# A change to a kernel

A Trainium2 kernel in raw Bass. Each change is traced through the code before it is run; then its result is given, and at the end why.

## The inputs

From the reference program:

~~~python
D_MODEL = 1024
BATCH = 1
SEQ = 1024
DEPTH = 1
HEAD_DIM = 64
A_HEADS = 8
B_HEADS = 8
IDX_HEADS = 8
IDX_DIM = 64
DILATED_PATTERNS = ((128, 1), (512, 4), (2048, 16))
TOPK_MAX = 256
D_A = A_HEADS * HEAD_DIM
D_B = B_HEADS * HEAD_DIM
D_FF = ((8 * D_MODEL + 767) // 768) * 256
ROPE_THETA = 10000.0
RMS_EPS = 1e-6
BLOCK = 128
ATTN_SCALE = HEAD_DIM ** -0.5
IDX_SCALE = (IDX_DIM ** -0.5) * (IDX_HEADS ** -0.5)
IN_SPLITS = (D_A, D_A, D_A, D_B, HEAD_DIM, HEAD_DIM, IDX_HEADS * IDX_DIM, IDX_DIM, IDX_HEADS, D_MODEL, D_MODEL)
IN_OFFSETS = tuple(int(o) for o in np.cumsum(IN_SPLITS)[:-1])
D_IN = int(sum(IN_SPLITS))
MLA_HEADS = 4
MLA_NOPE = 128
MLA_ROPE = 64
MLA_V = 128
Q_LORA = D_MODEL // 4
KV_LORA = D_MODEL // 8
MLA_QK = MLA_NOPE + MLA_ROPE
MLA_WIDTH = MLA_HEADS * MLA_V
DIFF_HEADS = 4
DIFF_D = 64
DIFF_V = 2 * DIFF_D
DIFF_QK_WIDTH = DIFF_HEADS * 2 * DIFF_D
DIFF_WIDTH = DIFF_HEADS * DIFF_V
MIX_WIDTH = MLA_WIDTH + DIFF_WIDTH
D_FF_2 = 4 * D_MODEL
def setup_inputs(seed=0):
    out = dict(first_inputs(seed))
    for name, value in second_inputs(seed + 1).items():
        if name != "x":
            out[name + "_2"] = value
    return out
def setup_inputs(seed=0):
    import zlib
    import numpy as np
    out = dict(_drawn_inputs(seed))
    spreads = {}
    factors = {'norm_mix': 4.861,
     'norm_ffn': 2.951,
     'attn_norm_w_2': 2.816,
     'q_a_norm_w_2': 8.0,
     'kv_a_norm_w_2': 8.0,
     'mla_q_norm_w_2': 8.0,
     'mla_k_norm_w_2': 8.0,
     'diff_q_norm_w_2': 5.674,
     'diff_k_norm_w_2': 6.226,
     'diff_out_norm_w_2': 41.178,
     'mlp_norm_w_2': 9.195}
    for name, (base, spread) in spreads.items():
        noise = np.random.default_rng([zlib.crc32(name.encode()), seed]).standard_normal(out[name].shape)
        drawn = base * np.exp(spread * noise) if base else spread * noise
        out[name] = __import__('jax').numpy.asarray(drawn.astype(out[name].dtype))
    for name, factor in factors.items():
        out[name] = (out[name] * factor).astype(out[name].dtype)
    return out
~~~

## The kernel

This version passes the check below. Parts that the changes do not touch are left out, as marked.

~~~python
from contextlib import ExitStack
import math
import numpy as np
import concourse.bass as bass
from concourse import mybir
F32 = mybir.dt.float32
F32R = mybir.dt.float32r
I32 = mybir.dt.int32
ACT = mybir.ActivationFunctionType
ALU = mybir.AluOpType
AX = mybir.AxisListType
P = 128
T = 1024
D = 1024
QT = T // P
DC = D // P
HALF = 512
CH = P * DC
# ... lines 19 to 58 left out
        self.sem, self.known, self.count = sem, known, 0
    def mark(self, *key, by=1):
        self.count += by
        self.known[key] = self.count
        return self.sem, by
    def at(self, *key):
        return self.sem, self.known.get(key, 1) if self.known is not None else 1
# ... lines 66 to 75 left out
def _emit(nc, ctx, known, a):
    base0 = (nc.sbuf_base + 63) // 64 * 64
    def at(name, offset, shape, dt=F32):
        return nc.alloc_sbuf_tensor_at(name, shape, dt, offset=base0 + offset)
    K = 1024
    G1, G2, WB, M0, X0, R0 = 0, 64 * K, 128 * K, 152 * K, 152 * K + 7424, 184 * K + 7424
    g1h, g1l = at("g1_hi", G1, [P, DC, T], F32R), at("g1_lo", G1 + 32 * K, [P, DC, T], F32R)
    g2h, g2l = at("g2_hi", G2, [P, DC, T], F32R), at("g2_lo", G2 + 32 * K, [P, DC, T], F32R)
    w_raw = [at(f"w_raw{s}", WB + 4 * K * s, [P, CH]) for s in range(2)]
    w_hi = [at(f"w_hi{s}", WB + 8 * K + 4 * K * s, [P, CH], F32R) for s in range(2)]
    w_lo = [at(f"w_lo{s}", WB + 16 * K + 4 * K * s, [P, CH], F32R) for s in range(2)]
    r_rep = at("r_rep", M0, [P, T])
# ... lines 88 to 102 left out
    xres = at("x_res", X0, [P, DC, T])
# ... lines 104 to 133 left out
    ta, tb = at("t_a", R0, [P, T]), at("t_b", R0 + 4 * K, [P, T])
    NB = {"x": X0, "r": R0, "y": X0 + 16 * K}
    nb = {k: {"sq": [at(f"sq_{k}{s}", o + 4 * K * s, [P, T]) for s in range(2)],
# ... lines 137 to 156 left out
    mqr = [at(f"mqr{p}", G1 + o * K, [P, T]) for p, o in enumerate((32, 56))]
    krz, qrt, qrl = (at(n, G1 + 40 * K, [P, T], dt) for n, dt in (("kr_z", F32), ("q_rope", F32), ("q_rope_lo", F32R)))
    sqn = at("sqn", G1 + 48 * K, [P, T])
    ssq = at("ss_q", G1 + 56 * K, [P, T])
    mrt, sskv = at("mrt", G1 + 52 * K, [P, T]), at("ss_kv", G1 + 52 * K, [P, T])
# ... lines 162 to 168 left out
    yst = [at(f"yst{s}", R0 + 4 * K * s, [P, QT, P]) for s in range(2)]
    B11, T1, B21, B22, T2, T4, T3 = range(7)
    A11, S1, A12, S4, S2, A22, S3 = range(7)
    B_AT = {B11: G2, T1: G2 + 8 * K, B21: G2 + 16 * K, T2: G2 + 24 * K, B22: G1, T4: G1 + 8 * K, T3: G1 + 16 * K}
# ... lines 173 to 179 stand in the diff
        return [[at(f"a_{n}{p}{q}", o[q] + d * K, [P, HALF], dt) for q in range(7)]
                for n, d, dt in (("hi", 0, F32R), ("lo", 2, F32R), ("raw", 2, F32))]
    a_ops = [a_slots(p) for p in range(2)]
    s2t = at("s2_raw", R0 + 12 * K, [P, HALF])
    READ_AT = {2: 1, 4: 2, 3: 3, 6: 5, 5: 7}
    big = [ctx.enter_context(nc.psum_tensor(f"big{s}", [P, T], F32)) for s in range(2)]
    tbank = [ctx.enter_context(nc.psum_tensor(f"tbank{s}", [P, HALF], F32)) for s in range(2)]
    obank = [ctx.enter_context(nc.psum_tensor(f"obank{s}", [P, HALF], F32)) for s in range(2)]
# ... lines 188 to 193 left out
    a_spill = dram("a_spill", [4 * DC, P, T])
    def sig(name):
        return Signal(ctx.enter_context(nc.semaphore(name)), known.setdefault(name, {}))
    w_in_dma = [sig(f"w_loaded{s}") for s in range(2)]
    s_whi, s_wlo = sig("w_hi_done"), sig("w_lo_done")
    s_big = sig("big_done")
    s_rel = sig("big_released")
# ... lines 201 to 228 left out
    s_yh, s_yl = sig("y_hi"), sig("y_lo")
    s_mm, s_msq = sig("max_prepared"), sig("head_squares")
    s_hn = sig("head_normed")
    s_mhi, s_mlq, s_mlk, s_mlo = sig("head_hi"), sig("query_lo"), sig("key_lo"), sig("query_rope_lo_placed")
    s_ptu = sig("pt_used")
    s_bf, s_bh, s_blo = sig("block_formed"), sig("block_hi"), sig("block_lo")
    s_ur = [sig(f"up_weights_loaded{n}") for n in range(2)]
    s_as, s_ah, s_al = sig("weight_sum"), sig("weight_block_hi"), sig("weight_block_lo")
    s_st = sig("product_done")
    s_ar, s_dr = sig("product_read_act"), sig("product_read_dve")
    s_fn, s_si, s_xlo = sig("act_formed"), sig("silu_done"), sig("act_lo")
    s_asp = [sig(f"act_spilled{n}") for n in range(2)]
    s_rl = [sig(f"act_loaded{n}") for n in range(DC)]
    s_xres, s_fin = sig("x_reloaded"), sig("lambda_ready")
    w_in, w_in2 = a["w_in"][0], a["w_in_2"][0]
    def cols(w, c0, n=P, k0=0, kn=None):
        kn = w.shape[0] if kn is None else kn
        return w[k0:k0 + kn, c0:c0 + n].rearrange("(k p) m -> p k m", p=P)
    def raw(s, k, m, o=0):
        return w_raw[s][:, o:o + k * m].rearrange("p (k m) -> p k m", k=k)
    pieces = {}
    def std(name, w, c0, k0=0, kn=None):
        kn_ = w.shape[0] if kn is None else kn
        pieces[name] = lambda s: [(raw(s, kn_ // P, P), cols(w, c0, P, k0, kn_))]
    def mixed(name, w, parts):
        pieces[name] = lambda s: [(raw(s, DC, P)[:, :, m0:m0 + n], cols(w, c0, n)) for m0, c0, n in parts]
# ... lines 255 to 278 left out
    OUT_OF = {"mlp1": "out", "mlp2": "out2"}
# ... lines 280 to 308 left out
    add = lambda *x: S.append(x)
# ... lines 310 to 383 left out
    def attend(units, filler, late, before=None):
# ... lines 385 to 429 left out
        for part in range(2):
# ... lines 431 to 454 left out
    for tiles, after in zip(batches[1:], ranks[1:]):
# ... lines 456 to 541 left out
        if stage in ("rope", "lin"):
            return x[0]
        if stage in ("kiwi", "kbvb", "uqr"):
# ... lines 545 to 549 left out
        if stage in ("up", "mh", "out"):
# ... lines 551 to 556 left out
        elif stage in ("mlp1", "mlp2"):
# ... lines 558 to 567 left out
    def last_outs(stage):
        return [W["out%s%d" % ("" if stage == "mlp1" else "2_", j)] for j in (DC - 2, DC - 1)]
# ... lines 570 to 573 left out
    def block_source(q, raw0, raw1):
        return {A11: raw0[:, 0:HALF], A12: raw0[:, HALF:T], A22: raw1[:, HALF:T], S2: s2t[:, :]}.get(q)
    def slot_free(stage, q, n):
        if n:
            return s_st.sem, s_st.base(stage) + 7 * (n - 1) + q + 1
        w = last_outs(stage)
        return s_big.at("w", w[0]) if q < 2 else (s_big.at("w", w[1]) if q < 4 else s_big.at("ss", "ffn" if stage == "mlp1" else "mlp2"))
# ... lines 581 to 617 left out
    def score_key(s, ti, part=-1):
# ... lines 619 to 621 left out
    def tgroups(st):
        last = st["tiles"][1] if st["causal"] else QT - 1
# ... lines 624 to 649 left out
    def nb_of(key):
        if key in ("q_a", "kv_a"):
            return nb["y"]
        if key == "attn2":
            return nb["f"]
        return nb["x" if key == "mix" else "r"]
# ... lines 656 to 659 left out
    def head_norm(which, h):
        n, m = nb["y" if h else "f"], 0 if which == "dq" else 1
        return n["sq"][m], n["rt"] if h else nb["f"]["ss"]
    def ss_of(key):
# ... lines 664 to 670 stand in the diff
    def load_bias(sp, h):
        sp.wait_ge(*s_brep.at(3))
        rows = b_spill[h][127:127 + P * (2 * T - 1)].rearrange("(p m) -> p m", p=P)
        sp.dma_start(dbias[h % 2][:, :], rows[:, 0:SPAN]).then_inc(*s_bl[h % 2].mark(h, by=16))
# ... lines 675 to 682 left out
    def _(pe):
        tn, on, pn = [0], [0], [0]
        holder, used, turn = [None, None], [0, 0], [0]
        job = {}
        def finished(b):
            turn[0] += 1
            used[b] = turn[0]
        def take(key, by):
            b = 1 - job["bank"] if job and job["bank"] is not None else (0 if used[0] <= used[1] else 1)
            if holder[b] is not None:
                last, reader = holder[b]
                pe.wait_ge(*reader.at(*last))
# ... lines 695 to 725 left out
        def weight_job(name, key, m, terms, by=s_rel, end=True):
# ... lines 727 to 739 left out
        def full_product(key, by, terms, ready=None):
# ... lines 741 to 771 left out
        for stage, *x in S:
# ... lines 773 to 823 left out
            elif stage == "v_t":
                name, = x
                src = vf if name[0] == "v" else (dvf if name[0] == "d" else mvf)
# ... lines 827 to 874 left out
            elif stage == "pv":
                s, part = x
# ... lines 877 to 880 left out
                groups = tgroups(st)
# ... lines 882 to 940 left out
            elif stage in BLOCKED:
                one = stage == "mlp1"
                out_stage, key, NJ = OUT_OF[stage], "ffn" if one else "mlp2", n_jobs(stage)
                ah, al, _ = a_ops[last_outs(stage)[1] % 2]
                st0 = s_st.loop(stage, total=7 * NJ)
                al0, ar0, dr0 = s_al.base(stage), s_ar.base(stage), s_dr.base(stage)
                p0 = 0 if used[0] <= used[1] else 1
                banks = [tbank[0][:, :], tbank[1][:, :], obank[0][:, :], obank[1][:, :], big[p0][:, 0:HALF], big[p0][:, HALF:T], big[1 - p0][:, 0:HALF]]
                def block_product(q, at_job):
                    pe.wait_ge(s_al.sem, at_job(7, al0 + q + 1))
# ... lines 951 to 957 left out
                for q in range(7):
# ... lines 959 to 961 left out
                    if q == 6:
                        last, reader = holder[1 - p0]
                        pe.wait_ge(*reader.at(*last))
                    block_product(q, lambda m, c: c)
                    if q == 0:
                        sum_of_squares(key)
                        assert pair[("ss", key)] == p0
                with pe.Fori(1, NJ, 1) as i:
                    for q in range(7):
                        if q < 2:
                            pe.wait_ge(s_ar.sem, i * 2 + (ar0 + q - 1))
# ... lines 973 to 980 stand in the diff
                    b1 = s_big.loop(stage, "down", gi, total=DC)
                    r1 = s_rel.base(stage, "down", gi)
                    with pe.Fori(0, DC // 2, 1) as i:
                        for u in range(2):
# ... lines 985 to 992 stand in the diff
                        s_big.known[("w", w1 + n)] = b1 + n + 1
                        s_big.known[(stage, "down", gi, n)] = b1 + n + 1
                for n in range(DC):
                    s_big.known[(stage, n)] = b1 + n + 1
# ... lines 997 to 1002 stand in the diff
                groups = groups1 if one else groups2
                pe.wait_ge(*s_nl.at("ffn" if one else "mlp2", DC - 1))
                for key, by in holder:
                    pe.wait_ge(*by.at(*key))
                p0 = 0 if used[0] <= used[1] else 1
                for gi, (f0, fn) in enumerate(groups):
                    w0 = W[f"gate{f0}" if one else f"up2_{f0}"]
                    n_up = 2 * fn if one else fn
                    last = gi == len(groups) - 1
                    b0 = s_big.loop(stage, "up", gi, total=n_up)
                    r0 = s_rel.base(stage, "up", gi)
                    with pe.Fori(0, n_up // 2, 1) as i:
                        for u in range(2):
                            pe.wait_ge(s_wlo.sem, i * 2 + (w0 + u + 1))
                            pe.wait_ge(s_rel.sem, i * 2 + (r0 + u - 1))
                            passes(big[(p0 + u) % 2], P, (w0 + u) % 2, chunk_terms(g2h, g2l)).then_inc(s_big.sem, 1)
# ... lines 1019 to 1025 left out
                    with pe.Fori(0, n_down // 2, 1) as i:
                        for u in range(2):
# ... lines 1028 to 1030 left out
                            passes(big[(p0 + u) % 2], P, (w1 + u) % 2, chunk_terms(g1h, g1l, fn, ready=ready)).then_inc(s_big.sem, 1)
# ... lines 1032 to 1073 left out
    def _(act):
        tn, pn, rn = [0], [0], [0]
        pt_log = []
        def split(w):
# ... lines 1078 to 1082 left out
            act.activation(w_hi[w % 2][:, :], w_raw[w % 2][:, :], ACT.Copy).then_inc(*s_whi.mark(w))
        def norm(key, j, xj, ready, gain, dest, free=(), scale=1.0):
# ... lines 1085 to 1089 left out
            last = key in ("ffn", "mlp2") and j == DC - 1
            for part in ("square", "hi") if last else ("hi", "square"):
                if part == "hi" and dest is not None:
                    act.activation(dest, xj, ACT.Copy, scale=gains[:, g:g + 1]).then_inc(*s_nh.mark(key, j))
                if part == "square":
                    if j >= 2:
                        act.wait_ge(*s_ss.at(key, j - 2))
# ... lines 1097 to 1103 stand in the diff
            else:
                act.wait_ge(*s_as.at(stage, q, n))
            act.wait_ge(*slot_free(stage, q, n))
            act.activation(ah[q][:, :], az[q][:, :] if src is None else src, ACT.Copy).then_inc(*s_ah.mark(stage, q, n))
        def read_bank(key, dest, width, free=()):
            act.wait_ge(*s_tb.at(*key))
            for f in free:
                act.wait_ge(*f)
            src = tbank[tn[0] % 2][:, 0:width]
            if len(dest.shape) == 3:
                src = src.rearrange("p (i m) -> p i m", i=dest.shape[1])
            act.activation(dest, src, ACT.Copy).then_inc(*s_te.mark(*key))
            tn[0] += 1
        def root(key, mean, dest, free=(), final=None):
            final = dest if final is None else final
# ... lines 1119 to 1126 left out
            act.activation(final, dest, ACT.Exp, scale=-0.5).then_inc(*s_r.mark(*key))
# ... lines 1128 to 1153 left out
        for stage, *x in S:
# ... lines 1155 to 1236 left out
            elif stage == "pv":
                s, part = x
# ... lines 1239 to 1263 left out
            elif stage == "up":
# ... lines 1265 to 1269 left out
                act.activation(g1h[:, j, :], ta[:, :], ACT.Copy).then_inc(*s_mgh.mark("m", j))
            elif stage in blocked_outs:
# ... lines 1272 to 1275 left out
                def square():
                    if j >= 2:
                        act.wait_ge(*s_ss.at(key, j - 2))
                    act.activation(nb_of(key)["sq"][j % 2][:, :], xres[:, j, :], ACT.Square).then_inc(*s_sq.mark(key, j))
# ... lines 1280 to 1311 left out
            elif stage in BLOCKED:
                one = stage == "mlp1"
                out_stage, NJ = OUT_OF[stage], n_jobs(stage)
                if one:
                    act.preload_act_table(ACT.Silu)
                groups = groups1 if one else groups2
                st0 = s_st.base(stage)
                s_ar.loop(stage, total=0)
                w1 = first_down(stage)
                def read(m, q, dest, scale=1.0):
                    act.wait_ge(s_st.sem, st0 + 7 * m + q + 1)
                    act.activation(dest, tbank[q][:, :], ACT.Copy, scale=scale).then_inc(*s_ar.mark(stage, m, q))
                def act_hi(gi, k):
                    gh, gl = down_buffers(stage, gi)
                    f = (groups[gi][0] + k)
# ... lines 1327 to 1340 stand in the diff
                        for q in (S2, A22):
                            weight_hi(stage, q, 0)
                        act.wait_ge(*s_bf.at(out_stage, T3))
# ... lines 1344 to 1350 stand in the diff
                        split(w1)
                        for k in range(2):
                            act_hi(0, k)
# ... lines 1354 to 1357 left out
                    if ahead:
                        for q in (S4, S2):
                            weight_hi(stage, q, m + 1)
                    else:
                        for k in range(4, 6):
                            act_hi(0, k)
                    if ahead:
# ... lines 1365 to 1371 stand in the diff
                    act_hi(0, k)
                for gi in range(len(groups)):
                    for j in range(DC):
                        if gi or j:
                            split(w1 + DC * gi + j + 1)
                        if gi + 1 < len(groups) and j < groups[gi + 1][1]:
                            act_hi(gi + 1, j)
                        if gi == len(groups) - 1 and one:
                            norm("final", j, xres[:, j, :], s_rel.at("mlp1", j), "final", None)
                            g = GAINS["final"][0] + j
                            norm("attn2", j, xres[:, j, :], s_rel.at("mlp1", j), "both", g2h[:, j, :],
                                 scale=gains[:, g:g + 1])
            elif stage in ("out", "out2"):
                j, = x
                norm("ffn" if stage == "out" else "mlp2", j, xres[:, j, :], s_rel.at(stage, j),
                     "ffn" if stage == "out" else "mlp2", g2h[:, j, :])
            elif stage in ("mlp1", "mlp2"):
# ... lines 1389 to 1391 left out
                for gi, (f0, fn) in enumerate(groups1 if one else groups2):
                    last = gi == len(groups1 if one else groups2) - 1
# ... lines 1394 to 1401 left out
                    with act.Fori(0, n_up // 2, 1) as i:
                        for u in range(2):
# ... lines 1404 to 1406 left out
                            act.activation(w_hi[sl][:, :], w_raw[sl][:, :], ACT.Copy).then_inc(s_whi.sem, 1)
                            if one and u == 0:
                                act.wait_ge(s_rel.sem, i * 2 + (r0 + 1))
                                act.activation(tsil[:, :], tg[:, :], ACT.Silu).then_inc(s_sg.sem, 1)
# ... lines 1411 to 1426 left out
                    else:
                        l1 = [w_in_dma[s].base("before", w1) for s in range(2)]
                        s_whi.count += DC
                        with act.Fori(0, DC // 2, 1) as i:
                            for u in range(2):
# ... lines 1432 to 1434 left out
                                act.activation(w_hi[sl][:, :], w_raw[sl][:, :], ACT.Copy).then_inc(s_whi.sem, 1)
# ... lines 1436 to 1449 left out
            elif stage == "dnorm":
                which, h = x
                _, rt = head_norm(which, h)
# ... lines 1453 to 1497 left out
    def _(dve):
# ... lines 1499 to 1502 left out
        on = [0]
# ... lines 1504 to 1557 left out
        for stage, *x in S:
# ... lines 1559 to 1778 left out
            elif stage == "nm":
# ... lines 1780 to 1788 left out
                for ti, i, _ in lanes(st, unit)[0:1]:
                    nk = keys(st, i)
                    c = 4 * (n % 2) + 2 * ti
                    p0 = st["prob"][0][n % 2][:, ti, 0:nk]
                    dve.wait_ge(*s_ex.at(*s, ti, maps - 1))
                    step(dve.reciprocal(rc[:, c:c + maps], sm[:, c:c + maps]), "rc", s, ti)
                    if maps == 1:
                        dve.tensor_scalar(p0, p0, rc[:, c:c + 1], None, ALU.mult).then_inc(*s_nrm.mark(s, ti))
# ... lines 1797 to 1802 left out
            elif stage == "oc":
# ... lines 1804 to 1811 left out
                else:
                    dve.tensor_copy(st["y"], obank[on[0] % 2][:, 0:2 * P]).then_inc(*s_oe.mark(s))
                on[0] += 1
            elif stage in ("ysplit", "y2split"):
                for j in x or range(DC):
                    if stage == "y2split":
                        src, hi, lo, key = (ym[:, j, :] if j < 4 else yd[:, j - 4, :]), g1h[:, j, :], g1l[:, j, :], ("y2", j)
                    else:
                        src, hi, lo, key = (ya[:, j, :] if j < 4 else yb[:, j - 4, :]), g2h[:, j, :], g2l[:, j, :], (j,)
                    dve.wait_ge(*s_yh.at(*key))
                    dve.tensor_tensor(lo, src, hi.bitcast(F32), ALU.subtract).then_inc(*s_yl.mark(*key))
            elif stage == "up":
# ... lines 1824 to 1829 left out
                dve.tensor_tensor(ta[:, :], ta[:, :], tb[:, :], ALU.add).then_inc(*s_mg.mark(j))
                dve.wait_ge(*s_mg.at(j))
            elif stage in ("out", "out2"):
# ... lines 1833 to 1836 left out
                dve.tensor_tensor(xres[:, j, :], big[pair[(stage, j)]][:, :], xres[:, j, :], ALU.add).then_inc(*s_rel.mark(stage, j))
                dve.wait_ge(*s_rel.at(stage, j))
                if stage not in blocked_outs:
                    norm_lo(key, j, xres[:, j, :], key, g2h[:, j, :], g2l[:, j, :])
                else:
                    block_operands(stage, key, j)
            elif stage in BLOCKED:
                one = stage == "mlp1"
                out_stage, NJ = OUT_OF[stage], n_jobs(stage)
                groups = groups1 if one else groups2
                p0 = pair[(stage, "p0")]
                st0 = s_st.base(stage)
                s_dr.loop(stage, total=0)
                def block_lo(q):
                    dve.wait_ge(*(s_bh.at(out_stage, q, 3) if q == T2 else s_bh.at(out_stage, q)))
# ... lines 1852 to 1858 stand in the diff
                    if isinstance(other, int):
                        dve.wait_ge(s_st.sem, st0 + 7 * m + other + 1)
                    dve.tensor_tensor(dest, one_, banks[other] if isinstance(other, int) else other, op).then_inc(*s_dr.mark(stage, m, what))
                def act_lo(gi, k):
                    gh, gl = down_buffers(stage, gi)
                    f = groups[gi][0] + k
# ... lines 1865 to 1888 stand in the diff
                    if final:
                        for k in range(2):
                            act_lo(0, k)
# ... lines 1892 to 1899 stand in the diff
                            act_lo(0, k)
# ... lines 1901 to 1913 stand in the diff
                        if gi + 1 < len(groups) and j < groups[gi + 1][1]:
                            act_lo(gi + 1, j)
# ... lines 1916 to 1923 stand in the diff
                            norm_lo("attn2", j, xres[:, j, :], "both", g2h[:, j, :], g2l[:, j, :])
            elif stage in ("mlp1", "mlp2"):
                one = stage == "mlp1"
                for gi, (f0, fn) in enumerate(groups1 if one else groups2):
                    last = gi == len(groups1 if one else groups2) - 1
                    p0 = pair[(stage, "p0", gi)]
# ... lines 1930 to 1933 left out
                    if one:
                        with dve.Fori(0, fn, 1) as i:
                            dve.wait_ge(s_big.sem, i * 2 + (b0 + 1))
                            dve.wait_ge(s_sg.sem, i + g0)
                            dve.tensor_tensor(tg[:, :], big[p0][:, :], r_rep[:, :], ALU.mult).then_inc(s_rel.sem, 1)
# ... lines 1939 to 1941 left out
                            dve.tensor_tensor(tact[:, :], big[1 - p0][:, :], tsil[:, :], ALU.mult).then_inc(s_rel.sem, 1)
                    else:
                        v0 = s_dv.loop(stage, gi, total=n_up)
                        with dve.Fori(0, n_up // 2, 1) as i:
                            for u in range(2):
                                dve.wait_ge(s_big.sem, i * 2 + (b0 + u + 1))
                                dve.wait_ge(s_dv.sem, i * 2 + (v0 + u))
                                dve.tensor_tensor(tg[:, :], big[(p0 + u) % 2][:, :], r_rep[:, :], ALU.mult).then_inc(s_rel.sem, 1)
# ... lines 1950 to 1977 left out
            elif stage in ("dnorm", "donorm"):
# ... lines 1979 to 1985 left out
                rt = head_norm(which, h)[1] if stage == "dnorm" else nb["y"]["rt"]
# ... lines 1987 to 1996 left out
            elif stage == "mn2":
# ... lines 1998 to 2000 left out
                if which == "q":
# ... lines 2002 to 2005 left out
                    src, dest, weight, root_ = mqr[h // 2][r, :], qrt[r, :], gains[r, g:g + 1], mrt[r, :]
                else:
                    src, dest, weight, root_ = krb[:, :], rkz[h % 2][:, :], gains[:, g:g + 1], mrt[:, :]
# ... lines 2009 to 2014 left out
            elif stage == "mn3" and x[0] == "k":
                h = x[1]
                dve.wait_ge(*s_mhi.at("k", "rope", h))
                dve.tensor_tensor(rkl[h % 2][:, :], rkz[h % 2][:, :], rk[h % 2][:, :].bitcast(F32), ALU.subtract).then_inc(*s_mlk.mark("k", h))
                dve.wait_ge(*s_mhi.at("k", h))
                dve.tensor_tensor(knl[h % 2][:, :], kz[h % 2][:, :], knh[h % 2][:, :].bitcast(F32), ALU.subtract).then_inc(*s_mlk.mark("kr", h))
# ... lines 2021 to 2027 left out
    def _(pool):
        def split(w):
# ... lines 2030 to 2033 left out
            pool.tensor_tensor(w_lo[s][:, :], w_raw[s][:, :], w_hi[s][:, :].bitcast(F32), ALU.subtract).then_inc(*s_wlo.mark(w))
        def weight_sum(stage, n, q, a, b, op, *waits):
            for w in waits:
                pool.wait_ge(*w)
            dest = s2t if q == S2 else a_ops[last_outs(stage)[1] % 2][2][q]
# ... lines 2039 to 2066 stand in the diff
                return
            n = nb_of(key)
            pool.wait_ge(*s_sq.at(key, j))
            sq = n["sq"][j % 2][:, :]
# ... lines 2071 to 2088 left out
        for stage, *x in S:
# ... lines 2090 to 2095 left out
            elif stage == "gate" or (stage == "lin" and x[0][:2] == "va"):
                z, name = (gst(x[0]) if stage == "gate" else vf), chunk_of(stage, x)
                pool.wait_ge(*s_arel.at(name))
                pool.tensor_tensor(z[:, :], z[:, :], r_rep[:, :], ALU.mult).then_inc(*s_gt.mark(name))
# ... lines 2100 to 2112 left out
            elif stage == "mn3" and x[0] == "q":
# ... lines 2114 to 2117 left out
                pool.tensor_tensor(qrl[r, :], qrt[r, :], rq[h % 2][r, :].bitcast(F32), ALU.subtract).then_inc(*s_mlq.mark("rope", h))
                pool.wait_ge(*s_mhi.at("q", h))
                pool.wait_ge(*s_mlq.at("rope", h))
                pool.tensor_tensor(qnl[h % 2][:, :], qz[h % 2][:, :], qnh[h % 2][:, :].bitcast(F32), ALU.subtract).then_inc(*s_mlq.mark("q", h))
            elif stage == "up":
                j, = x
                pool.wait_ge(*s_mgh.at("m", j))
                pool.tensor_tensor(g1l[:, j, :], ta[:, :], g1h[:, j, :].bitcast(F32), ALU.subtract).then_inc(*s_mgl.mark("m", j))
# ... lines 2126 to 2132 left out
            elif stage in BLOCKED:
                NJ, w1 = n_jobs(stage), first_down(stage)
# ... lines 2135 to 2140 left out
                pool.wait_ge(s_st.sem, st0 + 7 * (NJ - 1) + 2)
# ... lines 2142 to 2154 left out
            elif stage in ("mlp1", "mlp2"):
                one = stage == "mlp1"
                for gi, (f0, fn) in enumerate(groups1 if one else groups2):
                    last = gi == len(groups1 if one else groups2) - 1
# ... lines 2159 to 2198 left out
    def _(sp):
# ... lines 2200 to 2207 left out
        def column(name, col, rows, src, n=1, done=s_cst[3]):
# ... lines 2209 to 2250 left out
        for stage, *x in S:
# ... lines 2252 to 2284 left out
            elif stage == "ysplit":
# ... lines 2286 to 2292 left out
                sp.dma_start(xres[:, :, :], x_spill.rearrange("j p t -> p j t")).then_inc(*s_xres.mark("out", by=16))
# ... lines 2294 to 2299 left out
            elif stage in BLOCKED:
                one = stage == "mlp1"
                NJ, w1 = n_jobs(stage), first_down(stage)
# ... lines 2303 to 2332 stand in the diff
                for k in range(groups[0][1]):
                    if k % 2 == 0:
                        sp.wait_ge(s_st.sem, st0 + 7 * (NJ - 1) + (1, 2, 3, 5)[k // 2])
                    reload(0, k)
                spill(NJ - 1)
                for gi in range(len(groups)):
                    for j in range(DC):
                        load(w1 + DC * gi + j + 2)
                        if gi + 1 < len(groups) and j < groups[gi + 1][1]:
                            if gi and j == 0:
                                sp.wait_ge(*s_big.at(stage, "down", gi - 1, DC - 1))
                            elif j == 0:
                                for n in (NJ - 2, NJ - 1):
                                    sp.wait_ge(*s_asp[n % 2].at(stage, n))
                                sp.wait_ge(s_st.sem, st0 + 7 * NJ)
                            reload(gi + 1, j)
            elif stage in ("mlp1", "mlp2"):
                one = stage == "mlp1"
                for gi, (f0, fn) in enumerate(groups1 if one else groups2):
# ... lines 2352 to 2357 left out
                    with sp.Fori(skip, n_up // 2, 1) as i:
                        for u in range(2):
                            sp.wait_ge(s_wlo.sem, i * 2 + (w0 + u - 1))
                            f = (i + f0) * P if one else (i * 2 + (f0 + u)) * P
                            src = ups[u].rearrange("(k p) m -> p k m", p=P)[:, :, bass.ds(f, P)]
                            sp.dma_start(raw((w0 + u) % 2, DC, P), src).then_inc(w_in_dma[(w0 + u) % 2].sem, 16)
# ... lines 2364 to 2368 left out
                    down = a["w_down"][0] if one else a["w_down_2"][0]
                    with sp.Fori(0, DC // 2, 1) as i:
                        for u in range(2):
                            sp.wait_ge(s_wlo.sem, i * 2 + (w1 + u - 1))
                            src = down[P * f0:P * (f0 + fn), :].rearrange("(k p) m -> p k m", p=P)[:, :, bass.ds((i * 2 + u) * P, P)]
                            sp.dma_start(raw((w1 + u) % 2, fn, P), src).then_inc(w_in_dma[(w1 + u) % 2].sem, 16)
# ... lines 2375 to 2382 left out
            elif stage == "x1":
                j, = x
                sp.wait_ge(*s_hn.at("x1", j))
                sp.dma_start(x_spill[j], xres[:, j, :]).then_inc(*s_sp[j % 2].mark("x1", j, by=16))
# ... lines 2387 to 2403 left out
            elif stage == "y2split" and x[0] == Y2_ORDER[-1]:
# ... lines 2405 to 2407 left out
                sp.dma_start(xres[:, :, :], x_spill.rearrange("j p t -> p j t")).then_inc(*s_xres.mark("out2", by=16))
# ... lines 2409 to 2432 left out
~~~

## The check

Each version is built for the chip and then run in the instruction-level simulator with its race detector on. The run must end, and the outputs must be finite and agree with the reference within bounds. A version can fail by a data race, a semaphore race, a deadlock, NaN or inf, wrong values, a read of memory that it has not written, or a refusal by the build. The simulator fills memory that was never written with NaN and refuses most reads of bytes that still belong to an earlier tile. The race detector takes semaphore waits and drains, with what follows from them, as order. Queue order serves between TensorE's matmuls and transposes, except in the row-tile case below; on another engine it does not order a compute instruction's write after an earlier compute instruction's read, whatever the distance. It also counts as data races, when nothing orders them, two engines on one PSUM bank and 32-partition quadrant, reads included; two matmuls from different row tiles of one tiling mode into one bank and quadrant; and two Pool instructions in which different Q7 cores both read or both write the same 16 partitions, the cores being counted from each operand's start partition. A wait on an engine's compute instruction covers its earlier compute instructions. Most reads of SBUF or PSUM bytes last written under another tensor's name are refused, padding included.

## Change 1, to the kernel above

~~~diff
--- before.py
+++ after.py
@@ -173,7 +173,8 @@
     bh = [at(f"b_hi{q}", B_AT[q], [P, 4, HALF], F32R) for q in range(7)]
     bl = [at(f"b_lo{q}", B_AT[q] + 32 * K, [P, 4, HALF], F32R) for q in range(7)]
     bz = [at(f"b_raw{q}", B_AT[q] + 32 * K, [P, 4, HALF]) for q in range(7)]
-    crow = [[at(f"c{s}{r}", G1 + (24 + 32 * s + 4 * r) * K, [P, T]) for r in range(2)] for s in range(2)]
+    crow = [at(f"c{r}", G1 + (24 + 4 * r) * K, [P, T]) for r in range(2)]
+    u_raw = [w_raw, [at(f"u_raw{t}", G1 + (56 + 4 * t) * K, [P, CH]) for t in range(2)]]
     def a_slots(p):
         o = [WB + (8 + 4 * (1 - p)) * K, WB + (16 + 4 * (1 - p)) * K, WB + (8 + 4 * p) * K, WB + (16 + 4 * p) * K,
              R0, R0 + 4 * K, R0 + 8 * K]
@@ -664,7 +665,7 @@
         return {"kv_a": sskv, "q_a": ssq}.get(key) or nb_of(key)["ss"]
     def root_of(key):
         if {"ffn": "mlp1", "mlp2": "mlp2"}.get(key) in BLOCKED:
-            return nb["f"]["rt"]
+            return crow[1]
         return nb_of(key)["rt"]
     def r_of(key):
         return {"kv_a": rkv, "final": r_fin}.get(key, r_rep)
@@ -973,8 +974,7 @@
                         else:
                             pe.wait_ge(s_dr.sem, i * 7 + (dr0 - 7 + READ_AT[q]))
                         block_product(q, lambda m, c: i * m + c)
-                for b in range(2):
-                    finished(p0 if b == 0 else 1 - p0)
+                p0 = 1 - p0
                 for gi, (f0, fn) in enumerate(groups1 if one else groups2):
                     gh, gl = down_buffers(stage, gi)
                     w1 = first_down(stage) + DC * gi
@@ -985,8 +985,7 @@
                             pe.wait_ge(s_wlo.sem, i * 2 + (w1 + u + 1))
                             pe.wait_ge(s_rel.sem, i * 2 + (r1 + u - 1))
                             if gi == 0:
-                                pe.wait_ge(s_dr.sem, dr0 + 7 * NJ)
-                                pe.wait_ge(s_ar.sem, ar0 + 2 * NJ)
+                                pe.wait_ge(s_dr.sem, dr0 + 7 * (NJ - 1) + (7 if u else READ_AT[6]))
                             ready = (lambda k: s_xlo.at(stage, f0 + k)) if u == 0 else (lambda k: None)
                             passes(big[(p0 + u) % 2], P, (w1 + u) % 2, chunk_terms(gh, gl, fn, ready=ready)).then_inc(s_big.sem, 1)
                     for n in range(DC):
@@ -997,6 +996,7 @@
                     pair[(stage, n)] = (p0 + n) % 2
                     holder[(p0 + n) % 2] = ((stage, n), s_rel)
                     finished((p0 + n) % 2)
+                pe.wait_ge(s_ar.sem, ar0 + 2 * NJ)
                 pair[(stage, "p0")] = p0
             elif stage in ("mlp1", "mlp2"):
                 one = stage == "mlp1"
@@ -1097,7 +1097,7 @@
                     act.activation(n["sq"][j % 2][:, :], xj, ACT.Square, scale=scale).then_inc(*s_sq.mark(key, j))
         def weight_hi(stage, q, n):
             ah, _, az = a_ops[last_outs(stage)[1] % 2]
-            src = block_source(q, *w_raw)
+            src = block_source(q, *u_raw[n % 2])
             if q in (A11, A12, A22):
                 for t in range(2):
                     act.wait_ge(*s_ur[t].at(stage, n))
@@ -1327,14 +1327,16 @@
                     act.wait_ge(*s_rl[k].at(stage, f))
                     act.activation(gh[:, k, :], gl[:, k, :].bitcast(F32), ACT.Copy).then_inc(*s_mgh.mark(stage, f))
                 for m in range(NJ):
-                    c = crow[m % 2]
                     ahead = m + 1 < NJ
-                    if m >= 2:
-                        act.wait_ge(*s_asp[m % 2].at(stage, m - 2))
-                    if m == 1:
+                    if m and ahead:
+                        weight_hi(stage, A11, m + 1)
+                        weight_hi(stage, S1, m + 1)
+                    if m:
+                        act.wait_ge(*s_asp[(m - 1) % 2].at(stage, m - 1))
+                    else:
                         act.wait_ge(*s_r.at("ss", "ffn" if one else "mlp2"))
-                    read(m, 0, c[1][:, 0:HALF])
-                    read(m, 1, c[1][:, HALF:T], -1.0)
+                    read(m, 0, crow[1][:, 0:HALF])
+                    read(m, 1, crow[1][:, HALF:T], -1.0)
                     if m == 0:
                         act.wait_ge(*s_bf.at(out_stage, T4))
                         act.activation(bh[T4][:, :, :], bz[T4][:, :, :], ACT.Copy).then_inc(*s_bh.mark(out_stage, T4))
@@ -1344,7 +1346,7 @@
                         act.activation(bh[T3][:, :, :], bz[T3][:, :, :], ACT.Copy).then_inc(*s_bh.mark(out_stage, T3))
                         weight_hi(stage, S3, 0)
                     if ahead:
-                        for q in (A11, S1, A12):
+                        for q in (A11, S1, A12) if m == 0 else (A12,):
                             weight_hi(stage, q, m + 1)
                     else:
                         act.wait_ge(s_st.sem, st0 + 7 * m + 1)
@@ -1365,7 +1367,7 @@
                         weight_hi(stage, A22, m + 1)
                     if one:
                         act.wait_ge(*s_fn.at(stage, m, 0))
-                        act.activation(c[0][:, :], c[0][:, :], ACT.Silu).then_inc(*s_si.mark(stage, m))
+                        act.activation(crow[0][:, :], crow[0][:, :], ACT.Silu).then_inc(*s_si.mark(stage, m))
                     if ahead:
                         weight_hi(stage, S3, m + 1)
                 for k in range(6, groups[0][1]):
@@ -1852,7 +1854,8 @@
                     dve.wait_ge(*s_bf.at(out_stage, T3))
                     dve.tensor_tensor(bl[q][:, :, :], bz[q][:, :, :], bh[q][:, :, :].bitcast(F32),
                                       ALU.subtract).then_inc(*s_blo.mark(out_stage, q))
-                banks = {2: obank[0][:, :], 3: obank[1][:, :], 4: big[p0][:, 0:HALF], 5: big[p0][:, HALF:T], 6: big[1 - p0][:, 0:HALF]}
+                banks = {2: obank[0][:, :], 3: obank[1][:, :], 4: big[1 - p0][:, 0:HALF], 5: big[1 - p0][:, HALF:T], 6: big[p0][:, 0:HALF]}
+                c11, c12, c21, c22 = (crow[r][:, HALF * h:HALF * h + HALF] for r in range(2) for h in range(2))
                 def add(m, what, dest, one_, other, *waits, op=ALU.add):
                     for w in waits:
                         dve.wait_ge(*w)
@@ -1865,24 +1868,19 @@
                     dve.wait_ge(*s_mgh.at(stage, f))
                     dve.tensor_tensor(gl[:, k, :], gl[:, k, :].bitcast(F32), gh[:, k, :].bitcast(F32),
                                       ALU.subtract).then_inc(*s_xlo.mark(stage, f))
-                def scale_row(m, r, done):
-                    dve.wait_ge(*done)
-                    dve.tensor_tensor(crow[m % 2][r][:, :], crow[m % 2][r][:, :], r_rep[:, :], ALU.mult).then_inc(*s_fn.mark(stage, m, 2 * r))
                 def form(m, r):
-                    c = crow[m % 2]
-                    dve.wait_ge(*s_fn.at(stage, m, 2 * r))
+                    c = crow[r][:, :]
                     if one:
                         dve.wait_ge(*s_si.at(stage, m))
-                        ins = dve.tensor_tensor(c[1][:, :], c[1][:, :], c[0][:, :], ALU.mult)
+                        ins = dve.tensor_tensor(c, c, crow[0][:, :], ALU.mult)
                     else:
-                        ins = dve.scalar_tensor_tensor(out=c[r][:, :], in0=c[r][:, :], scalar=0.0, in1=c[r][:, :], op0=ALU.max, op1=ALU.mult)
-                    ins.then_inc(*s_fn.mark(stage, m, 2 * r + 1))
+                        ins = dve.scalar_tensor_tensor(out=c, in0=c, scalar=0.0, in1=c, op0=ALU.max, op1=ALU.mult)
+                    ins.then_inc(*s_fn.mark(stage, m, r))
                 block_lo(T2)
                 for m in range(NJ):
-                    c, final = crow[m % 2], m == NJ - 1
-                    c11, c12, c21, c22 = c[0][:, 0:HALF], c[0][:, HALF:T], c[1][:, 0:HALF], c[1][:, HALF:T]
+                    final = m == NJ - 1
                     at_ = lambda what: s_dr.at(stage, m, what)
-                    add(m, "c11", c11, c21, 2, s_ar.at(stage, m, 0), *([s_asp[m % 2].at(stage, m - 2)] if m >= 2 else []))
+                    add(m, "c11", c11, c21, 2, s_ar.at(stage, m, 0))
                     if m == 0:
                         block_lo(T4)
                         block_lo(T3)
@@ -1892,8 +1890,10 @@
                     add(m, "u2", c21, c21, 4, at_("c11"))
                     add(m, "p3", c12, c21, 3, at_("u2"), op=ALU.subtract)
                     add(m, "c12", c12, c12, c22, at_("p3"), s_ar.at(stage, m, 1))
-                    scale_row(m, 0, at_("c12"))
-                    if not one:
+                    dve.wait_ge(*at_("c12"))
+                    if one:
+                        dve.tensor_tensor(crow[0][:, :], crow[0][:, :], r_rep[:, :], ALU.mult).then_inc(*s_fn.mark(stage, m, 0))
+                    else:
                         form(m, 0)
                     if final:
                         for k in range(2, 4):
@@ -1901,13 +1901,16 @@
                     add(m, "u3", c21, c21, 6, at_("p3"))
                     add(m, "c22", c22, c22, c21, at_("u3"))
                     add(m, "c21", c21, c21, 5, at_("c22"))
+                    dve.wait_ge(*at_("c21"))
                     if final:
                         for k in range(4, 6):
                             act_lo(0, k)
-                    scale_row(m, 1, at_("c21"))
                     form(m, 1)
                 for k in range(6, groups[0][1]):
                     act_lo(0, k)
+                if not one:
+                    dve.tensor_tensor(r_rep[:, :], r_rep[:, :], r_rep[:, :], ALU.mult).then_inc(*s_fn.mark(stage, "square"))
+                    dve.wait_ge(*s_fn.at(stage, "square"))
                 for gi in range(len(groups)):
                     s_rel.known[(stage, "down", gi)] = s_rel.count
                     for j in range(DC):
@@ -1916,8 +1919,13 @@
                         dve.wait_ge(*s_big.at(stage, "down", gi, j))
                         if gi:
                             dve.wait_ge(*s_rel.at(stage, "part", gi - 1, j))
-                        last = gi == len(groups) - 1
-                        dve.tensor_tensor(xres[:, j, :], big[(p0 + j) % 2][:, :], xres[:, j, :],
+                        last, scaled_part = gi == len(groups) - 1, (ta, tb)[j % 2]
+                        if gi or j >= 2:
+                            dve.wait_ge(*(s_rel.at(stage, "part", gi, j - 2) if j >= 2 and not last else (
+                                s_rel.at(stage, j - 2) if j >= 2 else s_rel.at(stage, "part", gi - 1, DC - 2 + j))))
+                        dve.tensor_tensor(scaled_part[:, :], big[(p0 + j) % 2][:, :], r_rep[:, :], ALU.mult).then_inc(*s_fn.mark(stage, "down", gi, j))
+                        dve.wait_ge(*s_fn.at(stage, "down", gi, j))
+                        dve.tensor_tensor(xres[:, j, :], scaled_part[:, :], xres[:, j, :],
                                           ALU.add).then_inc(*(s_rel.mark(stage, j) if last else s_rel.mark(stage, "part", gi, j)))
                         if last and one:
                             dve.wait_ge(*s_rel.at(stage, j))
@@ -2039,28 +2047,29 @@
             pool.tensor_tensor(dest[:, :], a, b, op).then_inc(*s_as.mark(stage, q, n))
         def weight_lo(stage, n, q):
             ah, al, az = a_ops[last_outs(stage)[1] % 2]
-            src = block_source(q, *w_raw)
+            src = block_source(q, *u_raw[n % 2])
             pool.wait_ge(*s_ah.at(stage, q, n))
             if q in (S1, S4, S3):
                 pool.wait_ge(*s_as.at(stage, S2 if q == S1 else q, n))
             pool.tensor_tensor(al[q][:, :], az[q][:, :] if src is None else src, ah[q][:, :].bitcast(F32),
                                ALU.subtract).then_inc(*s_al.mark(stage, n, q))
         def weight_lo_early(stage, n):
-            az = a_ops[last_outs(stage)[1] % 2][2]
-            weight_sum(stage, n, S1, w_raw[1][:, 0:HALF], w_raw[1][:, HALF:T], ALU.add,
+            az, (raw0, raw1) = a_ops[last_outs(stage)[1] % 2][2], u_raw[n % 2]
+            weight_sum(stage, n, S1, raw1[:, 0:HALF], raw1[:, HALF:T], ALU.add,
                        s_ur[0].at(stage, n), s_ur[1].at(stage, n), slot_free(stage, S1, n))
-            weight_sum(stage, n, S2, az[S1][:, :], w_raw[0][:, 0:HALF], ALU.subtract, s_as.at(stage, S1, n),
+            weight_sum(stage, n, S2, az[S1][:, :], raw0[:, 0:HALF], ALU.subtract, s_as.at(stage, S1, n),
                        *([s_al.at(stage, n - 1, S2)] if n else []))
             weight_lo(stage, n, A11)
             weight_lo(stage, n, S1)
         def weight_lo_middle(stage, n):
-            weight_sum(stage, n, S4, s2t[:, :], w_raw[0][:, HALF:T], ALU.subtract, slot_free(stage, S4, n))
+            weight_sum(stage, n, S4, s2t[:, :], u_raw[n % 2][0][:, HALF:T], ALU.subtract, slot_free(stage, S4, n))
             weight_lo(stage, n, A12)
             weight_lo(stage, n, S4)
         def weight_lo_late(stage, n):
+            raw0, raw1 = u_raw[n % 2]
             weight_lo(stage, n, S2)
             weight_lo(stage, n, A22)
-            weight_sum(stage, n, S3, w_raw[1][:, 0:HALF], w_raw[0][:, 0:HALF], ALU.subtract, slot_free(stage, S3, n))
+            weight_sum(stage, n, S3, raw1[:, 0:HALF], raw0[:, 0:HALF], ALU.subtract, slot_free(stage, S3, n))
             weight_lo(stage, n, S3)
         def add_squares(key, j):
             if key in ("ffn", "mlp2") and j == DC - 1:
@@ -2303,30 +2312,32 @@
                 groups = groups1 if one else groups2
                 st0 = s_st.base(stage)
                 def up_weights(n):
-                    if n:
-                        sp.wait_ge(*s_al.at(stage, n - 1, S3))
+                    if n >= 2:
+                        sp.wait_ge(*s_al.at(stage, n - 2, S3))
+                    elif n:
+                        sp.wait_ge(*s_big.at("w", last_outs(stage)[1]))
                     else:
                         sp.wait_ge(s_wlo.sem, last_outs(stage)[1] + 1)
                     for t in range(2):
                         w, f = ((a["w_gate"][0], a["w_up"][0])[t], n) if one else (a["w_up_2"][0], 2 * n + t)
-                        sp.dma_start(raw(t, DC, P), cols(w, P * f)).then_inc(*s_ur[t].mark(stage, n, by=16))
+                        sp.dma_start(u_raw[n % 2][t][:, :].rearrange("p (k m) -> p k m", k=DC), cols(w, P * f)).then_inc(*s_ur[t].mark(stage, n, by=16))
                 def spill(n):
-                    sp.wait_ge(*s_fn.at(stage, n, 3))
+                    sp.wait_ge(*s_fn.at(stage, n, 1))
                     if one:
-                        sp.dma_start(a_spill[n], crow[n % 2][1][:, :]).then_inc(*s_asp[n % 2].mark(stage, n, by=16))
+                        sp.dma_start(a_spill[n], crow[1][:, :]).then_inc(*s_asp[n % 2].mark(stage, n, by=16))
                     else:
                         for r in range(2):
-                            sp.dma_start(a_spill[2 * n + r], crow[n % 2][r][:, :]).then_inc(*s_asp[n % 2].mark(stage, n, by=16))
+                            sp.dma_start(a_spill[2 * n + r], crow[r][:, :]).then_inc(*s_asp[n % 2].mark(stage, n, by=16))
                 def reload(gi, k):
                     f = groups[gi][0] + k
                     sp.wait_ge(*s_asp[(f if one else f // 2) % 2].at(stage, f if one else f // 2))
                     sp.dma_start(down_buffers(stage, gi)[1][:, k, :].bitcast(F32), a_spill[f]).then_inc(*s_rl[k].mark(stage, f, by=16))
                 up_weights(0)
-                for n in range(1, NJ):
+                up_weights(1)
+                for n in range(2, NJ):
                     up_weights(n)
-                    if n >= 2:
-                        spill(n - 2)
-                sp.wait_ge(*s_al.at(stage, NJ - 1, S3))
+                    spill(n - 2)
+                sp.wait_ge(*s_al.at(stage, NJ - 2, S3))
                 load(w1)
                 load(w1 + 1)
                 spill(NJ - 2)
~~~

### Trace

1. Hunks in order.
- `crow` shrinks to two tiles at G1+24K and G1+28K. `u_raw[1]` takes G1+56K and G1+60K, and `u_raw[0]` is `w_raw`.
- `root_of` gives `crow[1]`.
- PE: both `finished` calls go, `p0 = 1 - p0` comes in, and the first down jobs wait on `s_dr` at READ_AT[6] or 7. The `s_ar` wait moves to the end.
- ACT: `weight_hi` reads `u_raw[n % 2]`, A11 and S1 are hoisted, and the `s_asp` wait is for m-1. The `s_r` wait is at m=0, and Silu runs on `crow[0]`.
- DVE: the banks are renamed, `scale_row` goes, and `r_rep` is squared for mlp2. The down result is scaled through `ta`/`tb`.
- Pool: sources become `u_raw[n % 2]`.
- SP: `up_weights` runs two ahead, spills come from a single `crow`, and the load of w1 waits for `s_al(NJ-2, S3)`.

2. Space. `bh` for B22, T4 and T3 fills G1+0..24K, and `bl` fills G1+32K..56K. The ranges 24..32K and 56..64K are free, and each new tile is 4 KiB. No overlap inside the block.

3. First write of `u_raw[1]`. It lies over `g1l` chunks 6 and 7, which the out product reads. `sp.wait_ge(*s_big.at("w", last_outs(stage)[1]))` follows the last out product, and PE order covers the earlier ones. DMA writes the whole tile before ACT and Pool read it after `s_ur`.

4. Root in `crow[1]`. It lies on `g1h` chunk 7, read by earlier PE work. The root needs the sum of squares, a later PE job. Could the m=0 wait on `s_r` hang? The old ACT code waited for `s_r` at m=1, and ACT issues the root itself, so it must issue the root before that wait. The printed m=0 lines hold no root call, so it precedes the loop. The wait can be met, and it orders the root's use of `crow[1]` before `read(0, 0, ...)`.

5. PSUM names. PE's table has q4 and q5 in `big[p0]` and q6 in `big[1-p0]`, with the old p0. `pair[(stage, "p0")]` now holds the flipped value. DVE's `big[1 - p0]` for 4 and 5 and `big[p0]` for 6 therefore name the same banks.

6. Down job 0 writes q6's bank. DVE's order per job is c11, u2, p3, c12, u3, c22, c21, and the q6 read is u3, the fifth. `READ_AT[6]` = 5, so 7(NJ-1)+5 fits. Job 1 writes the banks of q4 and q5, whose last read is c21, the seventh, and it waits for 7. DVE may read q5 while job 0 runs, but in another 4 KiB pair of banks. Down work does not touch `tbank`, and the moved `s_ar` wait precedes later users. The dropped `finished` calls agree with the flip: the sum of squares used the old p0 last.

7. Single `crow`, job m. ACT waits `s_asp(m-1)` and then writes `crow[1]`. DVE's c11 waits `s_ar(m,0)`, which carries that spill wait, and the spill waited `s_fn(m-1,1)`. DVE's write over `crow[0]` is thereby ordered after the DMA read and after its own read in `form(m-1,1)`. `form(m,1)` reads c21 after the explicit wait on `at_("c21")`, and the sixth add is earlier on DVE. Silu waits `s_fn(m,0)`, and `form` waits `s_si`.

8. Is there a cycle? At m=1 ACT does A11 and S1 for job 2.
- They need `s_ur(2)`, products (1,0) and (1,1), and Pool's S1 sum.
- The load of 2 waits `s_al(0,S3)`, already supplied.
- Product (1,0) needs only `s_ar(0,0)` and weights made in iteration 0.
- `s_asp(0)` then needs spill 0, placed after `up_weights(2)`, and `s_fn(0,1)`, none of which needs ACT's iteration 1.

A middle m repeats this. At the last m, `spill(NJ-2)` sits behind two loads that wait for `s_al(NJ-2,S3)`, made before. It does not hang on printed lines.

9. Last jobs. NJ is 22 for mlp1 and 16 for mlp2, both even, so job NJ-1 reads `u_raw[1]` and NJ-2 reads `w_raw`. Loading w1 into `w_raw` after `s_al(NJ-2,S3)` is therefore right. Assuming group 1's `gl` is in G1, its chunks 6 and 7, where it has them, overwrite `u_raw[1]` after `st0 + 7 * NJ`, past all lo parts. Its `gh` chunks 6 and 7 overwrite `crow` only after both last spills.

10. Arithmetic. In mlp1, silu(g·r)·u is spilled and the down result is multiplied by r. In mlp2, relu(c)² lacks r², and `r_rep` is squared once before use, with a wait. `r_rep` is per token column and every product has the same layout. For mlp1 the next root comes after all squares of `xres`, hence after the last read of `r_rep`. In-place squaring is a legal SBUF operation, and `scaled_part` has one PSUM input.

11. `ta`/`tb` at R0 and R0+4K. On first use the S2 and A22 slots lie there, and `s_big` of down job 0 follows every block product. Reuse waits on the add two jobs back: `part(gi, j-2)`, `(stage, j-2)`, or `part(gi-1, 6+j)`.

12. `nb["r"]["sq"]` also starts at R0, and `norm("final", j, ...)` squares into it during mlp1's last group. Could DVE's write of `ta` at j=2 meet Pool reading square 0?
- ACT's square 0 is ordered: it waits `s_rel("mlp1", 0)`, and DVE's `norm_lo` needs ACT's later hi part.
- For Pool, DVE waits down job 2, and PE waited `s_wlo` for weight w1+2 of that group.
- ACT issues the split of w+j+1 in iteration j. If Pool keeps that order, its split of weight 2 follows `add_squares("final", 0)`, and the wait covers the read.
- Pool's loop is left out, so this link is not printed.

ACT's square j+2 waits `s_rel` of j+2, after DVE read `ta`.

13. `yst` also sits at R0. After mlp2, could the output stage write it while DVE uses `ta` for j=6? PE job 7 waits only for releases through 5. The output stage's waits are left out, so this stays undecided.

14. No printed line gives a fault. The riskiest access is DVE's write of `ta`/`tb` over `sq_r` and next to `yst`. For the first, `dve.wait_ge(*s_big.at(stage, "down", gi, j))` through `s_wlo` is the probable closure. If the version fails, a data race there comes first. The forecast is a pass, with moderate confidence.

Verdict before the run: it passes the check (chance of passing: 69 in 100).

### Result

The version failed with a semaphore race.

~~~text
SemaphoreRace: SP (I-20853) increments semaphore 175:up_weights_loaded0 from 16 to 32 and is not ordered after Activation (I-11558)'s wait for it >= 16, which can be met by SP (I-20850) (incremented it to 16) and also by this update: on hardware the wait may pass after either.
~~~

## Trying a fix

SP (I-20850) is the `t = 0` load of `up_weights(0)`, which lifts `up_weights_loaded0` to 16. SP (I-20853) is that of `up_weights(1)`, 16 to 32. Activation (I-11558) is the wait in `weight_hi` for block 0. Before the change, load 1 waited for `s_al.at(stage, 0, S3)`, which follows that wait. The new `elif n:` branch waits only for the last out product, so load 1 can be in flight with load 0, and its engines' increments can make up part of 16. The `n >= 2` branch has the same slip: `s_al.at(stage, n - 2, S3)` proves load n-2, not load n-1. Each load must follow the previous increments of its own semaphore. A wait before the shared `dma_start` covers both semaphores, both stages and every n, without new semaphores.

~~~diff
--- before.py
+++ after.py
@@ -2320,4 +2320,6 @@
                         sp.wait_ge(s_wlo.sem, last_outs(stage)[1] + 1)
                     for t in range(2):
+                        if n:
+                            sp.wait_ge(*s_ur[t].at(stage, n - 1))
                         w, f = ((a["w_gate"][0], a["w_up"][0])[t], n) if one else (a["w_up_2"][0], 2 * n + t)
                         sp.dma_start(u_raw[n % 2][t][:, :].rearrange("p (k m) -> p k m", k=DC), cols(w, P * f)).then_inc(*s_ur[t].mark(stage, n, by=16))
~~~

Load n of either semaphore is now issued after all 16 increments of load n-1, so it is ordered after everything a wait for n-1 counts. SP waits only on a DMA it has already issued, so no cycle arises, and the two buffers and the early issue remain. No tile or semaphore is added. The remaining risk is a hidden data race of `ta`/`tb` with `sq_r` or `yst`, whose waits are partly left out. A pass is more likely than not. Chance of passing: 77 in 100.

The patched version passed the check.

The run confirms that the added wait ends the race and that nothing behind it fails; the patched version was not run on a chip. It cures the fault and keeps both buffers. It gives up the overlap of load n with load n-1 on one semaphore, and SP's later work queues behind that wait. "Each load must follow the previous increments" is too strong: following the waits that count them also serves.

## Why change 1 failed

For a wait for at least a count, a later increment is safe when it is ordered after the wait, or after the increments that the wait counted. Before the change, `sp.wait_ge(*s_al.at(stage, n - 1, S3))` gave the first kind of order; the patch supplies the second.

A chip would be exposed too (not run). The Trainium skill's page on DMA says that two transfers in flight on one semaphore can fill a count before the first has fully landed, and reports stale partitions on trn2. ACT could split a partly loaded `w_raw`.

The trace in hindsight. Step 3 went wrong. It closed with "DMA writes the whole tile before ACT and Pool read it after `s_ur`", assuming that the count waited for on `s_ur` (32 in `mlp1` for load 1, in `u_raw[1]`) means that this load has landed. Load 2 waits only for job 0, so its increments can help to fill that count. The step checked the bytes of `u_raw[1]` but never asked which increments could make up the count.

The printed code shows it. `.then_inc(*s_ur[t].mark(stage, n, by=16))` does not depend on n % 2, while the buffer `u_raw[n % 2]` does.

Step 8 quoted `s_ur(2)` as a need of ACT and tested it for a cycle only. Step 9 checked which buffer the last jobs read, again without the count. The removed wait on `s_al(n - 1, S3)` was never listed with what it protected. Step 14's "No printed line gives a fault" was therefore false, and its guess that a data race on `ta`/`tb` would come first named the wrong place.

The suspicions left open in steps 12 and 13, on `sq_r` and `yst`, were not faults to the simulator: the patched version keeps those accesses unchanged and passes.

To carry over. When a change double-buffers a DMA load by relaxing the wait before it, check for each completion semaphore that the next increment is ordered after every wait for the previous one, or after the increments which that wait counts. The Trainium skill asks for one semaphore per in-flight slot.
